# A change to a kernel

A Trainium2 kernel in Tile. Each change is traced through the code before it is run; then its result is given, and at the end why.

## The inputs

From the reference program:

~~~python
D_MODEL = 1024
BATCH = 1
SEQ = 256
DEPTH = 1
HEAD_DIM = 64
N_DIFF_HEADS = D_MODEL // 2 // (2 * HEAD_DIM)
DIFF_WIDTH = N_DIFF_HEADS * 2 * HEAD_DIM
N_DIL_HEADS = D_MODEL // 2 // HEAD_DIM
DIL_WIDTH = N_DIL_HEADS * HEAD_DIM
MIX_WIDTH = DIFF_WIDTH + DIL_WIDTH
DIL_PATTERNS = ((128, 1), (512, 4), (2048, 16))
N_BUCKETS = 32
REL_MAX_DIST = 1024
Q_BLOCK = 128
N_EXPERTS = 16
EC_K = 2
D_FF = 256 * ((8 * D_MODEL // 3 + 255) // 256)
NORM_EPS = 1e-6
SUBLN_EPS = 1e-5
NEG = -1e30
DEPTH_2 = 2
GRID_W = 64
CTX_LEN = 256
N_MIXERS = 3
ROPE_THETA = 10000.0
LN_EPS = 1e-5
RMS_EPS = 1e-6
D_FF_2 = 4 * D_MODEL
MLA_HEADS = 8
MLA_Q_RANK = 512
MLA_KV_RANK = 256
MLA_NOPE = 128
MLA_ROPE = 64
MLA_V = 128
NA_HEADS = 16
NA_HEAD_DIM = D_MODEL // NA_HEADS
NA_WIN_ROWS = 8
NA_WIN_COLS = 16
GQA_HEAD_DIM = 128
GQA_Q_HEADS = D_MODEL // GQA_HEAD_DIM
GQA_KV_HEADS = GQA_Q_HEADS // 4
GQA_GROUP = GQA_Q_HEADS // GQA_KV_HEADS
_drawn_inputs = setup_inputs
def setup_inputs(seed=0):
    out = dict(first_inputs(seed))
    for name, value in second_inputs(seed + 1).items():
        if name != "x":
            out[name + "_2"] = value
    return out
def setup_inputs(seed=0):
    import zlib
    import numpy as np
    out = dict(_drawn_inputs(seed))
    spreads = {}
    factors = {'lam_q1': 3.134,
     'lam_q2': 8.0,
     'subln_g': 4.225,
     'norm2_g': 3.586,
     'norm_f_g': 2.85,
     'mla_q_norm_2': 8.0,
     'mla_kv_norm_2': 8.0,
     'na_b_qkv_2': 8.0,
     'na_rpb_2': 8.0}
    for name, (base, spread) in spreads.items():
        noise = np.random.default_rng([zlib.crc32(name.encode()), seed]).standard_normal(out[name].shape)
        drawn = base * np.exp(spread * noise) if base else spread * noise
        out[name] = __import__('jax').numpy.asarray(drawn.astype(out[name].dtype))
    for name, factor in factors.items():
        out[name] = (out[name] * factor).astype(out[name].dtype)
    return out
~~~

## The kernel

This version passes the check below. Parts that the changes do not touch are left out, as marked.

~~~python
import math
from contextlib import ExitStack
import numpy as np
import concourse.bass as bass
import concourse.tile as tile
from concourse import mybir
F32 = mybir.dt.float32
F32R = mybir.dt.float32r
AF = mybir.ActivationFunctionType
OP = mybir.AluOpType
AX = mybir.AxisListType
PSUM = bass.MemoryType.PSUM
# ... lines 13 to 18 left out
FJ = FF // 4
# ... lines 20 to 22 left out
COLS = {}
# ... lines 24 to 45 left out
def shape_constants():
# ... lines 47 to 49 left out
    mult = (np.abs(d) <= 64).astype(int) + (d % 4 == 0) + (d % 16 == 0)
    add = np.zeros((12, 511), np.float32)
    add[4:] = np.where(mult > 0, np.log(np.maximum(mult, 1)), NEG).astype(np.float32)
# ... lines 53 to 90 left out
class Loader:
    def __init__(self, bufs):
        self.free = dict(bufs)
        self.items = []
        self.next = 0
# ... lines 96 to 98 left out
    def add(self, key, tag, fn):
        self.items.append((key, tag, fn))
    def pump(self):
        while self.next < len(self.items) and self.next != self.hold:
            key, tag, fn = self.items[self.next]
# ... lines 104 to 108 left out
            self.next += 1
# ... lines 110 to 117 left out
def pull(gen, n=1):
    for _ in range(n):
        next(gen, None)
def drain(gen):
    for _ in gen:
        pass
class Kernel:
# ... lines 125 to 138 left out
    def copy(self, out, in_):
        self.flip ^= 1
        if self.flip:
            self.nc.scalar.copy(out, in_)
        else:
            self.nc.vector.tensor_copy(out, in_)
# ... lines 145 to 163 left out
    def kp(self, w, r0, nk, c0, ncol):
        W = w.shape[-1]
        return bass.AP(tensor=w.tensor, offset=w.offset + r0 * W + c0,
# ... lines 167 to 170 left out
    def rstd(self, out, ssq, scale, eps):
        self.nc.scalar.activation(out, ssq, AF.Sqrt, bias=self.eps[eps], scale=scale)
        self.nc.vector.reciprocal(out, out)
# ... lines 174 to 181 left out
    def run(self):
        tc, nc = self.tc, self.nc
        with ExitStack() as es:
            self.const = es.enter_context(tc.tile_pool(name="const", bufs=1))
            self.dram = es.enter_context(tc.tile_pool(name="scratch", bufs=1, space=DRAM))
            self.psp = es.enter_context(tc.tile_pool(name="ps", bufs=1, space=PSUM))
            self.s8p = es.enter_context(tc.tile_pool(name="s8", bufs=5, side="right", reuse_waits="tile"))
            self.cwp = es.enter_context(tc.tile_pool(name="cw", bufs=4, side="right", reuse_waits="tile"))
            es.enter_context(tc.manual_schedule())
# ... lines 191 to 198 left out
    def pool(self, es, name, side=None):
        kw = {} if side is None else {"side": side}
        return es.enter_context(self.tc.tile_pool(name=name, bufs=1, reuse_waits="tile", **kw))
# ... lines 202 to 228 left out
    def weight_loads(self):
# ... lines 230 to 233 left out
        def add(key, shape, src, q):
# ... lines 235 to 240 left out
            if key[0] != "c":
                self.split_order.append(key)
# ... lines 243 to 283 left out
    def convert(self):
# ... lines 285 to 293 left out
        for nm in ("wh", "wl"):
            x = pool.tile([128, 2048], F32R, name=nm, tag=nm + str(s), bufs=1)
            parts.append(x[:, :n].rearrange("p (a b) -> p a b", a=n0))
        h = n0 // 2
        for s in (slice(0, h), slice(h, n0)):
            nc.scalar.copy(parts[0][:, s], t[:, s])
# ... lines 300 to 321 left out
    def ada(self, layer, pool, nbuf, loader, q, q2, vector=12):
# ... lines 323 to 337 left out
        o, _ = COLS["adab"]
        bcol = self.cols[:, o + 48 * layer:o + 48 * layer + 48]
        def collect(ch, m, rhs):
# ... lines 341 to 349 left out
            if ch in (5, 11):
                gates.append(ch)
        gates = []
        def gate_rows():
            while gates:
                ch = gates.pop()
# ... lines 356 to 364 left out
        last = None
        for ch in range(vector):
# ... lines 367 to 374 left out
            if last is not None:
                collect(*last)
            m = pool.tile([128, 512], F32, name="adam", tag="adam", bufs=1)
            self.copy(m, p)
            last = (ch, m, sel)
            if ch < 11:
                yield ch
        collect(*last)
        if vector == 12:
            gate_rows()
        for ch in range(vector, 12):
            m = pool.tile([128, 512], F32, name="adam", tag="adam", bufs=1)
            for h in range(2):
                t = loader.take(("a", ch, h))
                for g in range(4):
                    s = self.sc32[:, 4 * h + g, 0:1]
                    if h + g == 0:
                        nc.vector.tensor_scalar(m, t[:, g], s, None, op0=OP.mult)
                    else:
                        nc.vector.scalar_tensor_tensor(m, t[:, g], s, m, op0=OP.mult, op1=OP.add)
# ... lines 395 to 417 left out
    def front(self, es, right):
        tc, nc, a = self.tc, self.nc, self.a
        fw = es.enter_context(tc.tile_pool(name="fw", bufs=2))
        q = nc.gpsimd
        tbd = self.dram.tile([12, 511], F32, name="tbd")
        f1 = self.pool(es, "f1")
# ... lines 424 to 442 left out
        next(ag)
        x = self.x
        xn = self.s8([128, 2, D], "xn")
        st = f1.tile([128, 2, 2], F32, name="st")
# ... lines 447 to 449 left out
        nc.vector.tensor_tensor_reduce(xn[:, 1], x[:, 1], x[:, 1], 1.0, 0.0, op0=OP.mult, op1=OP.add,
# ... lines 451 to 453 left out
        nc.scalar.activation(xn[:, 0], x[:, 0], AF.Copy, scale=st[:, 0, 1:2])
        nc.vector.tensor_scalar(xn[:, 1], x[:, 1], st[:, 1, 1:2], None, op0=OP.mult)
# ... lines 456 to 479 left out
        n2, _ = COLS["norm2"]
# ... lines 481 to 483 left out
        def proj(i):
# ... lines 485 to 494 left out
            if part == 0:
                qt = fw.tile([128, 2, 256], F32, name="qtm", tag="qtm", bufs=1)
                nc.scalar.copy(qt, p)
                yield
                p = self.transpose_to(qt, 0, 2, "d", "qtr", self.tab("flip"))
                nc.vector.tensor_scalar(qk[g][:, h:h + 2], p, 0.125, None, op0=OP.mult)
            elif part == 1:
                nc.scalar.copy(qk[g][:, 4 + h:6 + h], p)
            else:
                c0 = g * 512 + (i % 2) * 256
                nc.scalar.copy(v[:, :, c0:c0 + 256], p)
# ... lines 506 to 508 left out
        def scores(t, qt, hs):
# ... lines 510 to 521 left out
            nc.vector.tensor_scalar(mx, mx, -1.0, None, op0=OP.mult)
            for j in range(2):
                nc.scalar.activation(e[:, j], e[:, j], AF.Exp, bias=mx[:, j:j + 1], accum_out=sm[:, j:j + 1])
            nc.vector.reciprocal(sm, sm)
            return e, sm
        def diff_a(h, qt):
            e, r = scores(h, qt, (h, h))
            nc.vector.tensor_scalar(e[:, 0], e[:, 0], r[:, 0:1], None, op0=OP.mult)
            nc.vector.tensor_scalar(e[:, 1], e[:, 1], r[:, 1:2], nlam, op0=OP.mult, op1=OP.mult)
            nc.gpsimd.tensor_add(e[:, 0], e[:, 0], e[:, 1])
            return e
        def turn(e, n, name):
            p = self.bank("d", [128, 2, 2, 128], name)
            for j in range(n):
                for kt in range(2):
                    nc.tensor.transpose(p[:, j, kt], e[:, j, kt * 128:kt * 128 + 128], self.tab("flip"))
            pt = fw.tile([128, 2, 2, 128], F32, name="pt", tag="pt")
            self.copy(pt[:, :n], p[:, :n])
            return pt
        def diff_b(h, qt, pt):
            po = self.bank("d", [128, 128], "dpv")
            for kt in range(2):
                nc.tensor.matmul(po, pt[:, 0, kt], v[:, kt, h * 128:h * 128 + 128], start=kt == 0, stop=kt == 1)
            oo = o[:, qt, h * 128:h * 128 + 128]
            nc.vector.tensor_copy(oo, po)
            jk = fw.tile([128, 128], F32, name="jk", tag="jk")
            nc.scalar.activation(jk, oo, AF.Square, accum_out=ossq[:, qt, h:h + 1])
        def dil_a(i, qt):
            e, r = scores(8 + i, qt, (4 + 2 * i, 5 + 2 * i))
            for j in range(2):
                nc.vector.tensor_scalar(e[:, j], e[:, j], r[:, j:j + 1], None, op0=OP.mult)
            return e
        def dil_b(i, qt, pt):
            po = self.bank("d", [128, 2, 64], "dpv2")
            for j in range(2):
                for kt in range(2):
                    c0 = 512 + (2 * i + j) * 64
                    nc.tensor.matmul(po[:, j], pt[:, j, kt], v[:, kt, c0:c0 + 64], start=kt == 0, stop=kt == 1)
            c0 = 512 + 2 * i * 64
            self.copy(o[:, qt, c0:c0 + 128], po.rearrange("p a b -> p (a b)"))
        g = proj(0)
        next(g)
# ... lines 564 to 566 left out
        next(g2)
# ... lines 568 to 570 left out
        for i in range(2):
            nc.vector.tensor_tensor_reduce(lj, lv[:, 2 * i], lv[:, 2 * i + 1], 1.0, 0.0, op0=OP.mult,
# ... lines 573 to 581 left out
        units = [("diff", h, qt) for h in range(4) for qt in range(2)]
        units += [("dil", i, qt) for i in range(4) for qt in range(2)]
# ... lines 584 to 589 left out
        for n in range(len(units) + 2):
            if n < len(units):
                kind, i, qt = units[n]
                pend.append((kind, i, qt, (diff_a if kind == "diff" else dil_a)(i, qt)))
            done = pend.pop(0) if n >= 2 else None
            if done:
                kind, i, qt, e = done
                pt = turn(e, 1 if kind == "diff" else 2, "dt")
            g = proj(fill[n]) if n in fill else iter(())
            next(g, None)
            if n % 2 or n >= 12:
                pull(ag)
            if done:
                (diff_b if kind == "diff" else dil_b)(i, qt, pt)
# ... lines 604 to 608 left out
            if n == 15:
                self.rstd(or_, ossq, 1.0 / 128, 1e-5)
                for t in range(2):
                    for h in range(4):
                        oo = o[:, t, h * 128:h * 128 + 128]
                        nc.vector.tensor_scalar(oo, oo, or_[:, t, h:h + 1], 1.0 - lam_init, op0=OP.mult, op1=OP.mult)
# ... lines 615 to 619 left out
        py = [self.pair("pyf") for tt in range(2)]
        for i, _ in enumerate(self.proj_out([("f", "wout", i) for i in range(4)], oT, True, py)):
# ... lines 622 to 635 left out
        for tt in range(2):
            for k in range(0, 8, 4):
                pt = self.bank("d", [128, 4, 128], "trp3")
                for j in range(4):
                    nc.tensor.transpose(pt[:, j], x[:, tt, (k + j) * 128:(k + j + 1) * 128], self.ident)
                if k == 0:
                    nc.scalar.copy(x1T[:, k:k + 4, tt * 128:tt * 128 + 128], pt)
                else:
                    nc.vector.tensor_copy(x1T[:, k:k + 4, tt * 128:tt * 128 + 128], pt)
# ... lines 645 to 652 left out
        nc.vector.scalar_tensor_tensor(nm, nm, -1.0, st[:, :, 1], op0=OP.mult, op1=OP.mult)
        for tt in range(2):
            nc.scalar.activation(aff[:, tt], p[:, tt], AF.Exp, bias=nm[:, tt:tt + 1], scale=st[:, tt, 1:2],
                                 accum_out=rs[:, tt:tt + 1])
        nc.vector.reciprocal(rs, rs)
        for tt in range(2):
            nc.vector.tensor_scalar(aff[:, tt], aff[:, tt], rs[:, tt:tt + 1], None, op0=OP.mult)
        xs = [self.s8([128, 2, D], "xn2" + n, F32R) for n in "hl"]
        for tt in range(2):
            nc.scalar.activation(xn[:, tt], x[:, tt], AF.Copy, scale=st[:, tt, 1:2])
            nc.scalar.copy(xs[0][:, tt], xn[:, tt])
# ... lines 664 to 671 left out
        for _ in range(CAP // 8):
# ... lines 673 to 715 left out
    def expert_loads(self, right):
# ... lines 717 to 720 left out
        def tile_(name):
            p = eg[le.next // 3 % 2]
# ... lines 723 to 754 left out
    def experts(self, es, right, xs, oh, slots):
        tc, nc, a = self.tc, self.nc, self.a
        le = self.le
        xp = self.pool(es, "xe")
        self.load_tabs(1, xp, nc.gpsimd)
        xeT = xp.tile([128, 8, NE * CAP], F32, name="xeT")
        def gather(k):
# ... lines 762 to 767 left out
            if k % 2:
                nc.vector.tensor_scalar(xeT[:, k], p, self.col("norm2", k), None, op0=OP.mult)
            else:
                nc.scalar.activation(xeT[:, k], p, AF.Copy, scale=self.col("norm2", k))
        ew = self.pool(es, "ew")
        self.sw = self.rows = self.pool(es, "sw")
# ... lines 774 to 776 left out
        for e in range(NE):
            ps = {n: self.pair("eg" + n[2:3]) for n in ("w_gate", "w_up")}
            if e == 0:
                gather(0)
            for k in range(8):
# ... lines 782 to 785 left out
                for n in ("w_gate", "w_up"):
                    w = le.take((n, e, k))
                    for h in range(2):
                        for j in range(4):
                            c0 = j * FJ + h * 352
                            nc.tensor.matmul(ps[n][h][32 * j:32 * j + 32, :352],
                                             xeT[:, k, e * CAP:(e + 1) * CAP], w[:, c0:c0 + 352],
# ... lines 793 to 795 left out
                while got < want:
                    got += 1
                    next(ctx, None)
# ... lines 799 to 802 left out
            for h in range(2):
                nc.scalar.activation(h2[:, h], ps["w_gate"][h][:, :352], AF.Silu)
                nc.vector.tensor_mul(h2[:, h], h2[:, h], ps["w_up"][h][:, :352])
# ... lines 806 to 810 left out
            nc.scalar.copy(hT[:, :4], p)
# ... lines 812 to 820 left out
            nc.vector.tensor_scalar(sg, self.tab("iota"), self.idxg[:, e, 0:1], self.idxg[:, e, 1:2],
                                    op0=OP.is_equal, op1=OP.mult)
            py = [self.bank("d", [128, 512], "ey%d" % h) for h in range(2)]
            for i in range(6):
                for jj in range(2 if i < 5 else 1):
# ... lines 826 to 833 left out
                    if le.next == len(le.items) and self.lw.hold:
# ... lines 835 to 837 left out
            nc.scalar.copy(ye[:, :512], py[0])
# ... lines 839 to 847 left out
    def put(self, op, sl, src, scale=None, bias=None):
        nc = self.nc
        if len(op) == 1:
            o = op[0][sl]
            if scale is None:
                self.copy(o, src)
            elif bias is None:
                nc.vector.tensor_scalar(o, src, scale, None, op0=OP.mult)
            else:
                nc.vector.tensor_scalar(o, src, scale, bias, op0=OP.mult, op1=OP.add)
# ... lines 858 to 860 left out
        if scale is not None:
            nc.scalar.activation(hi, src, AF.Copy, scale=scale)
            nc.vector.scalar_tensor_tensor(lo, src, scale, hi.bitcast(F32), op0=OP.mult, op1=OP.subtract)
        else:
            nc.scalar.copy(hi, src)
            nc.vector.tensor_sub(lo, src, hi.bitcast(F32))
    def put_steps(self, op, sl, src):
        if len(op) == 1:
            self.copy(op[0][sl], src)
            yield
            return
        self.nc.scalar.copy(op[0][sl], src)
# ... lines 873 to 880 left out
    def modulate(self, op, src, name, tag, act=False):
        t = self.cm[name]
        for k in range(0, 8, 2):
            p = self.transpose_to(src, k, 2, tag, "mtr")
            for j in range(2):
                sc, sh = t[:, 0, k + j:k + j + 1], t[:, 1, k + j:k + j + 1]
                if act:
                    self.nc.scalar.activation(op[0][:, k + j], p[:, j], AF.Identity, bias=sh, scale=sc)
# ... lines 889 to 891 left out
    def modulate_x(self, op, x, name, tt, between=None):
# ... lines 893 to 897 left out
        for k in range(0, 8, 4):
            p.append(self.bank("d", [128, 4, 128], "mtx"))
            for j in range(4):
                nc.tensor.transpose(p[-1][:, j], x[:, tt, (k + j) * 128:(k + j + 1) * 128], self.ident)
        def full(k, act):
            f = self.tw.tile([128, 2, 128], F32, name="full", tag="full", bufs=3)
            for j in (k, k + 1):
                sc, sh = t[:, 0, j:j + 1], t[:, 1, j:j + 1]
                if act:
                    nc.scalar.activation(f[:, j - k], p[j // 4][:, j % 4], AF.Identity, bias=sh, scale=sc)
                else:
                    nc.vector.tensor_scalar(f[:, j - k], p[j // 4][:, j % 4], sc, sh, op0=OP.mult, op1=OP.add)
            return f
        def high(k, act, f):
            h = hi[:, k:k + 2, ts]
            nc.scalar.copy(h, f) if act else nc.vector.tensor_copy(h, f)
# ... lines 914 to 930 left out
    def layer_norm(self, x, acc, g):
        nc = self.nc
        st = [self.rows.tile([128, 2, 6], F32, name="bst%d" % tt, tag="bst%d" % tt, bufs=1) for tt in range(2)]
        mv = [self.rows.tile([128, 4], F32, name="bmv%d" % tt, tag="bmv%d" % tt, bufs=1) for tt in range(2)]
        def step(tt, hf):
# ... lines 936 to 938 left out
            nc.vector.scalar_tensor_tensor(z, z, ALPHA, y, op0=OP.mult, op1=OP.add)
# ... lines 940 to 943 left out
    def deviation(self, mv):
        self.nc.scalar.activation(mv[:, 2:3], mv[:, 1:2], AF.Sqrt, bias=self.eps[1e-5])
        self.nc.vector.reciprocal(mv[:, 2:3], mv[:, 2:3])
    def normalise(self, x, mv, tt):
        nc = self.nc
        self.deviation(mv)
        if tt == 0:
            nc.vector.scalar_tensor_tensor(mv[:, 3:4], mv[:, 0:1], -1.0, mv[:, 2:3], op0=OP.mult, op1=OP.mult)
            nc.scalar.activation(x[:, tt], x[:, tt], AF.Identity, bias=mv[:, 3:4], scale=mv[:, 2:3])
        else:
            nc.vector.tensor_scalar(x[:, tt], x[:, tt], mv[:, 0:1], mv[:, 2:3], op0=OP.subtract, op1=OP.mult)
# ... lines 955 to 971 left out
    def rank_norm(self, p, n, dst):
        nc = self.nc
        st = self.sw.tile([128, 2], F32, name="rnst", tag="rnst", bufs=4)
        nc.scalar.activation(dst, p, AF.Square, accum_out=st[:, 0:1])
        self.rstd(st[:, 1:2], st[:, 0:1], 1.0 / n, 1e-6)
        nc.vector.tensor_scalar(dst, p, st[:, 1:2], None, op0=OP.mult)
    def mla(self, who, hT, kT, vv, kp, split, ql, mk_oT, ebuf):
# ... lines 979 to 984 left out
        for tt in range(2):
# ... lines 986 to 989 left out
            if tt == 1:
                for _, f in ws:
# ... lines 992 to 996 left out
        for tt in range(2):
# ... lines 998 to 1003 left out
            if tt == 1:
                for _, f in ws:
# ... lines 1006 to 1016 left out
        def rotated_keys():
# ... lines 1018 to 1024 left out
            nc.scalar.copy(kp, p)
# ... lines 1026 to 1028 left out
        for i in range(2):
            wu, f = self.weight((w, "ukv", i), split)
            for h2 in range(2):
                p = self.bank("d", [128, 2, 256], "pkn")
                for u in range(2):
                    for kk in range(2):
                        c0 = (2 * h2 + u) * 256
                        self.mm(p[:, u], [t[:, kk, c0:c0 + 128] for t in wu], [t[:, kk] for t in ckT],
                                kk == 0, kk == 1)
                h = 4 * i + 2 * h2
                self.copy(kT[:, h:h + 2], p)
            yield
            for tt in range(2):
# ... lines 1042 to 1045 left out
                self.copy(vv[:, tt, i * 512:(i + 1) * 512], p.rearrange("p a b -> p (a b)"))
# ... lines 1047 to 1054 left out
        keys = [(kT, kp, vv)]
        if who == 0:
            kpc = sw.tile([128, 256], F32R, name="kpc2")
            nc.scalar.copy(kpc, self.kpc)
# ... lines 1059 to 1063 left out
        scale = 192.0 ** -0.5
        qq = {}
        def query_a(hp):
# ... lines 1067 to 1073 left out
            nc.scalar.copy(qn, p)
# ... lines 1075 to 1093 left out
        def query_c(hp):
            qn, qr = qq[hp]
            if who == 0:
# ... lines 1097 to 1102 left out
                nc.scalar.copy(qp[0], p)
# ... lines 1104 to 1112 left out
        def score(n, hp, qt, qn, qp):
            if who == 0:
                ps = self.pair("msc")
            else:
                ps = [self.bank("d", [128, nk], "msc%d" % u) for u in range(2)]
            qs = slice(qt * 128, qt * 128 + 128)
            for i, (kt_, kp_, _) in enumerate(keys):
                ks = slice(i * 256, i * 256 + 256)
                for u in range(2):
                    nc.tensor.matmul(ps[u][:, ks], qn[:, u, qs], kt_[:, 2 * hp + u], start=True, stop=False)
                for u in range(2):
                    if who == 0:
                        nc.tensor.matmul(ps[u][:, ks], qp[0][:, u, qs], kp_, start=False, stop=False)
                        nc.tensor.matmul(ps[u][:, ks], qp[1][:64, u, qs], kp_[:64], start=False, stop=True)
                    else:
                        nc.tensor.matmul(ps[u][:, ks], qp[64 * u:64 * u + 64, qs], kp_[64 * u:64 * u + 64, :],
# ... lines 1129 to 1131 left out
            for u in range(2):
                nc.vector.tensor_reduce(st[:, u:u + 1], ps[u], axis=AX.X, op=OP.max)
            nc.vector.tensor_scalar(st[:, 0:2], st[:, 0:2], -scale, None, op0=OP.mult)
            for u in range(2):
                nc.scalar.activation(e[:, u], ps[u], AF.Exp, bias=st[:, u:u + 1], scale=scale,
                                     accum_out=st[:, 2 + u:3 + u])
            return e, st
        def divide(e, st):
            nc.vector.reciprocal(st[:, 2:4], st[:, 2:4])
            nc.scalar.activation(e[:, 0], e[:, 0], AF.Copy, scale=st[:, 2:3])
            nc.vector.tensor_scalar(e[:, 1], e[:, 1], st[:, 3:4], None, op0=OP.mult)
        def turn(e):
            pts = []
            for u in range(2):
                p = self.bank("d", [128, nt, 128], "mpt")
                for kt in range(nt):
                    nc.tensor.transpose(p[:, kt], e[:, u, kt * 128:kt * 128 + 128], self.ident)
                pt = sw.tile([128, nt, 128], F32, name="mptS", tag="mptS", bufs=2)
                if u == 0:
                    nc.scalar.copy(pt, p)
                else:
                    nc.vector.tensor_copy(pt, p)
                pts.append(pt)
            return pts
        def value(hp, qt, pts):
            po = self.bank("c", [128, 2, 128], "mpo")
            for u in range(2):
                h = 2 * hp + u
                for kt in range(nt):
                    nc.tensor.matmul(po[:, u], keys[kt // 2][2][:, kt % 2, h * 128:h * 128 + 128], pts[u][:, kt],
                                     start=kt == 0, stop=kt == nt - 1)
            return self.put_steps(oT, (slice(None), slice(2 * hp, 2 * hp + 2), slice(qt * 128, qt * 128 + 128)), po)
# ... lines 1164 to 1170 left out
        units = [(hp, qt) for hp in range(4) for qt in range(2)]
        es = {}
        store = iter(())
        for n in range(len(units) + 2):
            pts = None
            if n >= 2:
                pts = turn(es.pop(n - 2)[0])
            next(store, None)
# ... lines 1179 to 1182 left out
            if n >= 1 and n - 1 in es:
                divide(*es[n - 1])
            if n < len(units):
                hp, qt = units[n]
                es[n] = score(n, hp, qt, *qq[hp])
            drain(store)
            if n % 2 and n < 7:
                query_b(n // 2 + 1)
            if n >= 2:
                store = value(*units[n - 2], pts)
            yield
        drain(store)
    def resid_norm(self, x, ys, layer, which, who, g):
        nc = self.nc
        st = self.rows.tile([128, 2, 2, 6], F32, name="bst", tag="bst", bufs=1)
        mv = self.rows.tile([128, 2, 2], F32, name="bmv", tag="bmv", bufs=1)
        r = self.rows.tile([128, 2], F32, name="brs", tag="brs", bufs=1)
        for tt in range(2):
            y = ys[tt]
            z = x[:, tt].rearrange("p (a b) -> p a b", a=2)
            for hf in range(2):
                gs = g(hf)
                nc.vector.tensor_mul(y[hf], y[hf], gs)
                nc.vector.scalar_tensor_tensor(z[:, hf], z[:, hf], ALPHA, y[hf], op0=OP.mult, op1=OP.add)
# ... lines 1207 to 1209 left out
            nc.vector.reciprocal(r[:, tt:tt + 1], r[:, tt:tt + 1])
            nc.vector.tensor_scalar(x[:, tt], x[:, tt], mv[:, tt, 0:1], r[:, tt:tt + 1],
                                    op0=OP.subtract, op1=OP.mult)
            yield
    def row(self, src, off, n, bufs):
        t = self.rows.tile([128, n], F32, name="row", tag="row", bufs=bufs)
        self.nc.gpsimd.dma_start(t, self.row_bcast(src, off, n))
        return t
    def affine(self, x, gname, bname, layer, n, bufs):
        nc = self.nc
        for c0 in range(0, D, n):
            s = slice(c0, c0 + n)
            for nm, op in ((gname, OP.mult), (bname, OP.add)):
                t = self.row(self.a[nm], layer * D + c0, n, bufs)
                nc.gpsimd.tensor_tensor(x[:, :, s], x[:, :, s], t[:, None, :].to_broadcast([128, 2, n]), op=op)
    def mlp(self, who, layer, hT, split, acc, done=None, late=2):
        nc = self.nc
        w = "xc"[who]
        def hidden(c):
# ... lines 1229 to 1239 left out
            if not split:
                h = self.sw.tile([128, 2, 256], F32, name="hs", tag="mptS", bufs=2)
                nc.vector.scalar_tensor_tensor(h, p, 0.0, u, op0=OP.max, op1=OP.mult)
# ... lines 1243 to 1245 left out
            nc.vector.scalar_tensor_tensor(u, p, 0.0, u, op0=OP.max, op1=OP.mult)
            nc.scalar.copy(hs[0], u)
# ... lines 1248 to 1281 left out
        if late == 2:
            for hn in hidden(15):
                yield
            hs.append(hn)
        for c in range(whole, 16):
            ws.append(self.weight((w, "w2", layer, c), split))
# ... lines 1288 to 1291 left out
        for tt in range(2):
            for hf in range(2):
# ... lines 1294 to 1296 left out
                if tt + hf == 2:
                    for _, f in ws:
# ... lines 1299 to 1301 left out
    def proj_out(self, keys, oT, split, ys, done=None):
        if split:
# ... lines 1304 to 1316 left out
            for tt in range(2):
                for hf in range(2):
                    for i in range(2):
                        part(2 + i, tt, hf, ws[i])
                    if tt + hf == 2:
                        for _, f in ws:
# ... lines 1323 to 1328 left out
        for tt in range(2):
            for hf in range(2):
# ... lines 1331 to 1335 left out
                if tt == 1 and hf == 1:
                    for _, f in ws:
# ... lines 1338 to 1369 left out
    def ctx_stream(self):
# ... lines 1371 to 1379 left out
        def mk():
            oT.append(s8([128, 8, 256], "oT"))
# ... lines 1382 to 1385 left out
        py = {}
# ... lines 1387 to 1389 left out
                    py[tt, hf] = self.bank("c", [128, 512], "pyc")
                return py[tt, hf]
            return fn
        class Y:
            def __init__(s, tt):
                s.tt = tt
            def __getitem__(s, hf):
                return py[s.tt, hf]
        g = [self.row(self.modrow[0], (2 + 0) * 1024 + hf * 512, 512, 2) for hf in range(2)]
        rn = self.resid_norm(x, [Y(0), Y(1)], 0, 0, 1, lambda hf: g[hf])
        for tt in self.proj_out([("c", "mwo", i) for i in range(4)], oT, False,
                                [[bank(tt, hf) for hf in range(2)] for tt in range(2)]):
            if tt is not None:
                next(rn)
            yield
        drain(rn)
        hT = self.fm(8, False, None, "hcT2")
        yield from self.modulate(hT, x, "c0m", "c")
        self.affine(x, "ln1_g", "ln1_b", 0, 512, 2)
        self.debug("ca0", x)
        yield
        acc = s8([128, 2, D], "accc")
        yield from self.mlp(1, 0, hT, False, acc)
        g2 = [self.row(self.modrow[0], (2 + 1) * 1024 + hf * 512, 512, 2) for hf in range(2)]
        yield from self.resid_norm(x, [acc[:, tt].rearrange("p (a b) -> a p b", a=2) for tt in range(2)], 0, 1, 1,
                                   lambda hf: g2[hf])
        self.ctx2 = self.dram.tile([128, 2, D], F32, name="ctx2")
        nc.gpsimd.dma_start(self.ctx2, x)
        yield
    def filler(self):
        nc = self.nc
        lf = Loader({"a": 2})
        ag = self.ada(1, self.fp, 2, lf, nc.gpsimd, nc.gpsimd, ADA_VECTOR)
        next(ag)
        lf.pump()
        yield
        c2 = None
        for ch in ag:
            if ch == 4:
                self.modulation("c1a", 1, (0, 1), 1, "l2g0", "l2b0")
                self.modulation("x1a", 1, (0, 1), 0, "l2g0", "l2b0")
            if ch == ADA_VECTOR and c2 is None:
                c2 = self.s8([128, 2, D], "c2")
                nc.scalar.dma_start(c2, self.ctx2)
            yield
        self.modulation("x1m", 1, (3, 4), 0, "l1g1", "l1b1")
        self.hcT = [self.fp.tile([128, 8, 256], F32R, name="hcT" + n, tag="adaw", bufs=2) for n in "hl"]
        t = self.cm["c1a"]
        for k in range(0, 8, 2):
            p = self.transpose_to(c2, k, 2, "c", "mtr")
            for j in (k, k + 1):
                f = self.tw.tile([128, 256], F32, name="fullc", tag="full", bufs=3)
                nc.scalar.activation(f, p[:, j - k], AF.Identity, bias=t[:, 1, j:j + 1], scale=t[:, 0, j:j + 1])
                nc.scalar.copy(self.hcT[0][:, j], f)
                nc.gpsimd.tensor_sub(self.hcT[1][:, j], f, self.hcT[0][:, j].bitcast(F32))
            yield
    def na_attention(self, q, kvc, kvx):
        nc = self.nc
        rt = self.rtab
        W = 127
        bb = []
        bias = {}
        def new_bias(pool, **kw):
            b = pool.tile([128, 2, 14, 64], F32, name="nbias%d" % len(bb), **kw)
            nc.gpsimd.memset(b[:, :, 0:4], 0.0)
            nc.gpsimd.memset(b[:, :, 10:14], 0.0)
            bb.append(b)
            load_bias(len(bb) - 1)
        def load_bias(i):
            t = bb[i % 3]
            for s in range(2):
                for j in range(2):
                    nc.gpsimd.dma_start(t[64 * s:64 * s + 64, j, 4:10],
                                        bass.AP(tensor=rt.tensor,
                                                offset=rt.offset + (2 * i + j) * 15 * W + (5 - s) * W,
                                                ap=[[1, 64], [W, 6], [1, 64]]))
            m = self.tab("namask")
            nc.gpsimd.tensor_add(t[:, :, 4:10], t[:, :, 4:10],
                                 m[:, None, None, :].to_broadcast([128, 2, 6, 64]))
            bias[i] = t
# ... lines 1470 to 1476 stand in the diff
            ps = self.pair("nsc")
            qs = slice(qt * 128, qt * 128 + 128)
            for m, (kk, _) in enumerate(order(qt)):
                for j in range(2):
                    own = slice(64 * j, 64 * j + 64)
                    self.mm(ps[j][:, m * 256:m * 256 + 256], [t[own, qs] for t in q(i)], [t[own] for t in kk(i)],
                            True, True)
            e = es_[:, n % 2]
            st = pool.tile([128, 4], F32, name="nst", tag="nst", bufs=4)
            r0 = 6 if qt == 0 else 0
            for j in range(2):
                b = bias[i][:, j, r0:r0 + 8].rearrange("p a b -> p (a b)")
# ... lines 1489 to 1521 stand in the diff
        new_bias(self.fp, tag="adaw", bufs=2)
        yield
# ... lines 1524 to 1539 stand in the diff
        drain(store)
    def tail(self, es):
        tc, nc, a = self.tc, self.nc, self.a
        self.tw = self.pool(es, "tw")
        wa = self.pool(es, "wa", "right")
        ef = es.enter_context(ExitStack())
        self.fp = self.pool(ef, "fp", "right")
        e0 = es.enter_context(ExitStack())
        self.set_slots([self.pool(e0, "wb", "right"), wa, self.tw])
        fill = self.filler()
        next(fill)
        x = self.x
        st = self.tw.tile([128, 2, 2], F32, name="tst", tag="tst")
        with ExitStack() as e1:
            self.sw = self.pool(e1, "mlaw")
            for tt in range(2):
                jk = self.sw.tile([128, D], F32, name="tjk", tag="tjk", bufs=1)
                nc.scalar.activation(jk, x[:, tt], AF.Square, accum_out=st[:, tt, 0:1])
                self.rstd(st[:, tt, 1:2], st[:, tt, 0:1], 1.0 / D, 1e-6)
                nc.vector.tensor_scalar(x[:, tt], x[:, tt], st[:, tt, 1:2], None, op0=OP.mult)
            hT = self.fm(8, True, "f", "hT")
            for tt in range(2):
                self.convert()
                self.modulate_x(hT, x, "x0a", tt)
            t = self.sw.tile([128, D], F32, name="nrow", tag="tjk", bufs=1)
            nc.gpsimd.dma_start(t, self.row_bcast(a["norm_f_g"], 0, D))
            nc.gpsimd.tensor_mul(x, x, t[:, None, :].to_broadcast([128, 2, D]))
            self.debug("xf", x)
            kT, v = self.s8([128, 8, 256], "kTx"), self.s8([128, 2, D], "vx")
            kp = self.sw.tile([128, 256], F32R, name="kpx", tag="kpx")
            ql = self.sw.tile([128, 2, 512], F32, name="ql", tag="tjk", bufs=1)
            eb = self.s8([128, 2, 2, 512], "meb")
            oT = []
            def mk():
                oT.extend(self.fm(8, True, "f", "oT"))
                return oT
            n = 0
            for _ in self.mla(0, hT, kT, v, kp, True, ql, mk, lambda n: eb[:, n % 2]):
                n += 1
                if n in MLA_PULLS:
                    self.ada_tag = "c" if n < 15 else "d"
                    pull(fill)
                    self.ada_tag = "c"
        def new_acc():
            return [self.pair("accx") for tt in range(2)]
        def rows(layer, which, gn):
            return (self.row(self.modrow[layer], which * 1024, 1024, 2),
                    self.row(a[gn], layer * D, 1024, 2))
        def norm(acc, rows):
            mv, step = self.layer_norm(x, acc, rows[0])
            def done(tt, hf):
                step(tt, hf)
                if (tt, hf) == (0, 1):
                    self.normalise(x, mv[0], 0)
            return mv[1], done
        def nothing():
            pass
        def finish(mv, layer, name, gn, bn, before, between):
            hT = self.fm(8, True, "f", "hTx")
            bn = self.row(a[bn], layer * D, 1024, 2)
            before()
            self.modulate_x(hT, x, name, 0, lambda: self.normalise(x, mv, 1))
            between()
            self.modulate_x(hT, x, name, 1)
            for t, op in ((gn, OP.mult), (bn, OP.add)):
                nc.gpsimd.tensor_tensor(x, x, t[:, None, :].to_broadcast([128, 2, D]), op=op)
            return hT
        self.rows = self.pool(es, "rows")
        self.vbias = self.tw.tile([128, D], F32, name="vbias", tag="t4h", bufs=1)
        nc.gpsimd.dma_start(self.vbias, self.row_bcast(a["na_b_qkv"], 2048, D))
        acc = new_acc()
        r = rows(0, 0, "ln1_g")
        mv, done = norm(acc, r)
        for i, _ in enumerate(self.proj_out([("x", "mwo", i) for i in range(4)], oT, True, acc, done)):
            pull(fill, PROJ_PULLS[i])
        hT = finish(mv, 0, "x0m", r[1], "ln1_b", nothing, lambda: pull(fill))
        self.debug("xa0", x)
        with ExitStack() as e1:
            self.sw = self.pool(e1, "mlpw")
            acc = new_acc()
            r = rows(0, 1, "ln2_g")
            mv, done = norm(acc, r)
            n = 0
            for _ in self.mlp(0, 0, hT, True, acc, done, 1):
# ... lines 1624 to 1636 left out
            o, _ = COLS["bqkv"]
            nc.vector.tensor_scalar(self.bq, self.cols[:, o:o + 8], 0.125, None, op0=OP.mult)
# ... lines 1639 to 1642 left out
            def qt(t):
                if t % 4 == 0 and len(ql) == t // 4:
                    n = "lh"[t // 4]
                    ql.append(self.tw.tile([128, 4, 256], F32R, name="ql" + n, tag="t4" + n, bufs=1))
# ... lines 1647 to 1654 left out
        with ExitStack() as e1:
# ... lines 1656 to 1659 left out
            next(att)
# ... lines 1661 to 1666 left out
            for i in range(4):
                g = self.na_proj(*self.weight(("x", "qkv", 0, i), True), 0, i, hT, qt, "d")
                next(g)
                drain(prev)
                next(g)
# ... lines 1672 to 1681 left out
        r = rows(1, 0, "ln1_g")
        mv, done = norm(acc, r)
        drain(self.proj_out([("x", "nwo", i) for i in range(4)], oT, True, acc, done))
        with ExitStack() as e1:
# ... lines 1686 to 1692 left out
            g = self.row(self.modrow[1], 1024, 1024, 2)
            mv, step = self.layer_norm(x, acc, g)
            def store(q, tt, hf):
                s = slice(hf * 512, hf * 512 + 512)
                q.dma_start(a["out"][tt * 128:tt * 128 + 128, s], x[:, tt, s])
            def last(tt, hf):
# ... lines 1699 to 1705 left out
                for hf in range(2):
                    s = slice(hf * 512, hf * 512 + 512)
                    z = x[:, tt, s]
                    if tt == 0:
                        nc.gpsimd.tensor_mul(z, z, lg[:, s])
                        nc.gpsimd.tensor_add(z, z, lb[:, s])
                        store(nc.gpsimd, tt, hf)
                    else:
                        nc.vector.scalar_tensor_tensor(z, z, mv[1][:, 0:1], lg[:, s], op0=OP.subtract, op1=OP.mult)
                        nc.vector.scalar_tensor_tensor(z, z, mv[1][:, 2:3], lb[:, s], op0=OP.mult, op1=OP.add)
                        store(nc.sync, tt, hf)
            drain(self.mlp(0, 1, hT, True, acc, last))
# ... lines 1718 to 1762 left out
~~~

## The check

Each version is built for the chip and then run in the instruction-level simulator with its race detector on. The run must end, and the outputs must be finite and agree with the reference within bounds. A version can fail by a data race, a semaphore race, a deadlock, NaN or inf, wrong values, a read of memory that it has not written, or a refusal by the build. The simulator fills memory that was never written with NaN and refuses most reads of bytes that still belong to an earlier tile. Tile gives a tile its slot at its first write; tiles of one tag take their slots in the order in which the code first writes them, while other ready work may be reordered; a deadlock over slots is found when the kernel is built.

## Change 1, to the kernel above

~~~diff
--- before.py
+++ after.py
@@ -1470,7 +1470,7 @@
         for i in range(2):
             new_bias(self.sw)
         oT, pool = yield
-        pts_ = self.rows.tile([128, 2, 4, 128], F32, name="npt", tag="row", bufs=2)
+        pts = [self.rows.tile([128, 2, 4, 128], F32, name="npt", tag="row", bufs=2) for _ in range(2)]
         def order(qt):
             return [kvx, kvc] if qt == 0 else [kvc, kvx]
         def score(n, i, qt):
@@ -1489,33 +1489,25 @@
                 nc.vector.tensor_tensor_reduce(e[:, j], ps[j], b, 1.0, -3e38, op0=OP.add, op1=OP.max,
                                                accum_out=st[:, j:j + 1])
             nc.vector.tensor_scalar(st[:, 0:2], st[:, 0:2], -1.0, None, op0=OP.mult)
+            return e, st
+        def power(e, st):
             for j in range(2):
                 nc.scalar.activation(e[:, j], e[:, j], AF.Exp, bias=st[:, j:j + 1], accum_out=st[:, 2 + j:3 + j])
-            return e, st
-        def divide(e, st):
-            nc.vector.reciprocal(st[:, 2:4], st[:, 2:4])
-            nc.scalar.activation(e[:, 0], e[:, 0], AF.Copy, scale=st[:, 2:3])
-            nc.vector.tensor_scalar(e[:, 1], e[:, 1], st[:, 3:4], None, op0=OP.mult)
         def turn(e):
-            pts = []
+            ps = []
             for j in range(2):
                 p = self.bank("d", [128, 4, 128], "npt")
                 for kt in range(4):
                     nc.tensor.transpose(p[:, kt], e[:, j, kt * 128:kt * 128 + 128], self.tab("flip64"))
-                pt = pts_[:, j]
-                if j == 0:
-                    nc.scalar.copy(pt, p)
-                else:
-                    nc.vector.tensor_copy(pt, p)
-                pts.append(pt)
-            return pts
+                ps.append(p)
+            return ps
         def value(i, qt, pts):
             po = self.bank("c", [128, 128], "npo")
             for kt in range(4):
                 vv = order(qt)[kt // 2][1]
                 for j in range(2):
                     c0 = (2 * i + j) * 64
-                    nc.tensor.matmul(po[64 * j:64 * j + 64, :], vv[:, kt % 2, c0:c0 + 64], pts[j][:, kt],
+                    nc.tensor.matmul(po[64 * j:64 * j + 64, :], vv[:, kt % 2, c0:c0 + 64], pts[:, j, kt],
                                      start=kt == 0, stop=kt == 3, skip_group_check=True)
             return self.put_steps(oT, (slice(None), i, slice(qt * 128, qt * 128 + 128)), po)
         es_ = self.fp.tile([128, 2, 2, 512], F32, name="nes", tag="adaw", bufs=2)
@@ -1524,16 +1516,27 @@
         units = [(i, qt) for i in range(8) for qt in range(2)]
         es = {}
         store = iter(())
-        for n in range(len(units) + 2):
-            pts = turn(es.pop(n - 2)[0]) if n >= 2 else None
-            next(store, None)
-            if n >= 1 and n - 1 in es:
-                divide(*es[n - 1])
+        for n in range(len(units) + 3):
+            last = es.get(n - 1)
+            if last:
+                nc.vector.reciprocal(last[1][:, 2:4], last[1][:, 2:4])
+            turned = turn(es[n - 2][0]) if n - 2 in es else None
             if n < len(units):
                 es[n] = score(n, *units[n])
+            if turned:
+                nc.scalar.copy(pts[n % 2][:, 0], turned[0])
+            next(store, None)
+            if last:
+                e, st = last
+                nc.scalar.activation(e[:, 0], e[:, 0], AF.Copy, scale=st[:, 2:3])
+                nc.vector.tensor_scalar(e[:, 1], e[:, 1], st[:, 3:4], None, op0=OP.mult)
+            if n < len(units):
+                power(*es[n])
+            if turned:
+                nc.vector.tensor_copy(pts[n % 2][:, 1], turned[1])
             drain(store)
-            if n >= 2:
-                store = value(*units[n - 2], pts)
+            if n >= 3:
+                store = value(*units[n - 3], pts[(n - 1) % 2])
             if n % 2 and n // 2 + 3 < 8:
                 load_bias(n // 2 + 3)
             yield
~~~

### Trace

1. The diff in order.
   - `pts_`, one tile [128,2,4,128] F32 of tag "row", becomes a list `pts` of two such tiles. The tag keeps `bufs=2`.
   - `score` now ends after the negated maximum. The Exp loop moves to `power(e, st)`, and `divide` is removed.
   - `turn` returns its two "d" PSUM tiles and copies neither.
   - `value` indexes `pts[:, j, kt]` instead of `pts[j][:, kt]`.
   - The loop runs `len(units) + 3` = 19 trips instead of 18. Reciprocal, scaling and the two evacuations stand inline, and `value` lags by three units.

2. Python names. Inside `value`, `pts` is the parameter, one tile, and `pts[:, j, kt]` is [128,128], the operand shape used before. In the loop `pts[n % 2][:, 0]` is [128,4,128], the shape of `turned[0]`. `last` is a tuple or None and `turned` a list or None, so both truth tests are sound. The loop's `e, st = last` rebinds generator locals, while `score`, `power` and `turn` use their own locals or parameters. `ps` inside `turn` is local too. No name is missing.

3. First trips of the loop.
   - n=0: `es.get(-1)` is None and `-2 in es` is false. `score(0)` writes `es_[:,0]`, then `power` writes its Exp and `st[:,2:4]`.
   - n=1: `last` is unit 0. The reciprocal acts on `st[:,2:4]`, which `power` wrote at n=0. `score(1)` writes `es_[:,1]`. Unit 0 is scaled, ACT on half 0 and DVE on half 1. Then comes `power(1)`.
   - n=2: unit 1's reciprocal is issued. `turn` transposes scaled unit 0 from `es_[:,0]`, then `score(2)` overwrites that half. Evacuations go to `pts[0]`.
   - n=3: `turn` takes unit 1 and evacuates to `pts[1]`. `value(units[0], pts[(3-1)%2])` reads `pts[0]`, which holds unit 0.

   The arithmetic per unit is unchanged: maximum, negation, Exp with sum, reciprocal, scale, transpose.

4. A middle trip, n=8. `turn` reads unit 6 from `es_[:,0]`, and `score(8)` writes the same half afterwards. Could DVE overwrite before PE has read? The transposes come first in the code and both go through tile `es_`, so the write-after-read wait is Tile's. The copies fill `pts[0]`. Its previous content, unit 4, was read by `value(units[4], pts[(7-1)%2])` at n=7, again earlier in the code. `value` at n=8 reads `pts[1]`, unit 5, filled at n=7. Parity holds.

5. Last trips.
   - n=15: `score(15)` is issued and `turn` takes unit 13.
   - n=16: `last` is unit 15, which is scaled. `turn` takes unit 14 into `pts[0]`, and `value` takes unit 13 from `pts[1]`.
   - n=17: `es.get(16)` is None. `turn` takes unit 15 into `pts[1]`, and `value` takes unit 14 from `pts[0]`.
   - n=18: `14+2` is long past and `16 in es` is false, so `turned` is None. `value(units[15], pts[(18-1)%2])` reads `pts[1]`.

   The closing `drain(store)` stores the last result. All 16 units reach oT once.

6. Does the accumulator reach its reader in time? `power` issues ACT with `accum_out=st[:, 2 + j:3 + j]` at n. DVE's reciprocal on the same tile comes at n+1, and ACT's Copy with `scale=st[:, 2:3]` comes after that. The Trainium skill's VectorE page warns that a same-engine read-after-write needs a semaphore. DVE does have such a pair, the reciprocal and the scalar operand `st[:, 3:4]`. Both are tile accesses outside any critical section, so Tile sets the wait. `st` has 4 slots and a life of two trips. At n=4 the fifth tile needs the first, last read at n=1. Closed.

7. Tag "row". The new tile's 4096 bytes per partition equal a `rows` tile of 1024 F32, so neither slot size nor count grows. Can the second tile starve another? `pts[0]` is first written at n=2 and `pts[1]` at n=3. The earlier rows of `finish` end in its gpsimd `tensor_tensor`. The next printed takers are `r = rows(1, 0, "ln1_g")`, after the attention block, and the last reads of `pts` are at n=17 and n=18. For the printed takers the slots free in order. Lines 1661-1666 and 1672-1681 are left out, so a row tile held there cannot be excluded.

8. PSUM. `turn` now holds two "d" banks through `score`, and one of them through `power`. How many "d" banks exist? `modulate_x` keeps two "d" tiles before reading either, and `experts` keeps `py` as two "d" banks, so at least two. Between `turn` and the last evacuation the loop takes only `self.pair("nsc")`, and `value` takes "c" after both evacuations. The next `turn` follows the readers of both banks. Inside the generator there is no cycle.

9. Interleaving with the caller. `na_proj(..., hT, qt, "d")` also uses "d" and is itself a generator kept as `prev`. If it kept a "d" tile unread across a pull of `att`, `turn` would have to live on one free bank, and the copy from `turned[0]` would have to free it for `turned[1]`. Does it keep one? The body of `na_proj` and the pull sites are left out. Nothing printed shows a live "d" tile at a pull, so this remains a possibility only.

10. Queue cycles. At trip n, PE has transposes, score matmuls, then value matmuls. ACT has the copy from `turned[0]`, the store step, the scale and Exp. DVE has the reciprocal, the reduces and the negation of `score`, the scale, the copy from `turned[1]` and the last part of the store, from `drain(store)`. Each wait points to an instruction earlier in the code: the ACT copy waits for this trip's transposes and last trip's value, and value waits for both copies. No wait points forward.

11. The store generator. `next(store)` and `drain(store)` both precede the new `value`, so one "c" tile of this stream is live at a time, as `po` needs. At n=3 `store` is still the empty iterator, and `next(gen, None)` form is used. Closed.

12. Bias tiles. At n=1 `load_bias(3)` rewrites `bb[0]`, last read by `score(1)` earlier in the same trip. At n=9 `load_bias(7)` rewrites `bb[1]`, read by units 8 and 9 (i=4), also earlier. Lag in `value` does not touch bias.

13. The extra yield. The loop yields 19 times where it yielded 18. The old final `drain(store)` already stood after the last yield, so the caller had to exhaust the generator. A drain adapts, while an exact count would drop the last store. The pull lines are left out.

14. Bank collisions and operands. `turned[0]` is read by ACT and `turned[1]` by DVE, in different banks. The skill's PSUM page makes any two engines on one bank and quadrant at once an error, and Tile serializes same-bank pairs of two engines within a tile. The evacuations go from PSUM to F32 SBUF, which is legal on both engines, and gpsimd gains no PSUM operand.

15. Weighing. No certain fault appears. The riskiest new access is holding both "d" banks across `score`. It is closed inside the generator by `nc.vector.tensor_copy(pts[n % 2][:, 1], turned[1])` before the yield, and left open only toward the unseen `na_proj`. A slot deadlock there ranks first among the possible faults, then a row slot held in unseen lines, then a counted pull. The forecast is a pass.

Verdict before the run: it passes the check (chance of passing: 77 in 100).

### Result

The version passed the check.

## Why change 1 passed

A near version produced NaN or inf:

~~~text
NonfiniteError: bst0_13053 has 512 nonfinite elements, 33.33333333333333%
~~~

From that version to this one:

~~~diff
--- before.py
+++ after.py
@@ -1521,7 +1521,7 @@
             if last:
                 nc.vector.reciprocal(last[1][:, 2:4], last[1][:, 2:4])
+            turned = turn(es[n - 2][0]) if n - 2 in es else None
             if n < len(units):
                 es[n] = score(n, *units[n])
-            turned = turn(es[n - 2][0]) if n - 2 in es else None
             if turned:
                 nc.scalar.copy(pts[n % 2][:, 0], turned[0])
~~~

The easiest break is the reuse of `es_[:, n % 2]`. Unit n writes the same half that unit n-2 occupies, and the transposes of unit n-2 share a trip with `score(n)`, as they did before the change. What keeps it right is that `turned = turn(es[n - 2][0])` stands before `es[n] = score(n, *units[n])`. The deciding rule comes from the language and the code: Tile orders accesses to a tile by their order in the code. PE therefore reads first, and the DVE write waits.

The near version swaps the two. At n=2, `score(2)` overwrites scaled unit 0, and `turn` then transposes unit 2's raw biased scores, before `power` has taken their Exp. Tile orders this faithfully, so no race is reported. The values are wrong.

The message names `bst0` with 512 nonfinite elements, a third of 128 × 2 × 6 = 1536. Likely the raw scores still hold a huge mask term such as `NEG`, the product with v stays finite, and its square overflows in the layer-norm statistics. The mask table and the statistics call are left out, so that last link is not pinned.

The other links hold too: `value` reads `pts[(n - 1) % 2]`, filled one trip earlier, and 19 trips deliver all 16 units.

On a chip. No chip run of this version is shown, and a pass in the simulator leaves that open.

The trace in hindsight. The forecast was right. Step 4 decided it, with step 3: the transposes precede the overwrite of the same half of `es_`, and the `pts` parity holds. Recounted: 4096 bytes per `pts` tile, the fifth `st` tile at n=4, `load_bias(7)` into `bb[1]` at n=9, last `pts` reads at n=17 and n=18.

Steps 7, 9 and 13 rested on left-out lines. The pass settles their doubts for this build: no slot deadlock from two "d" banks against `na_proj` or from "row", and no pull count that loses the last store. Step 15 ranked the two "d" banks as riskiest. The near version shows that the order of `turn` and `score` was the nearer danger.

To carry over. When a software-pipelined loop is reordered over a buffer indexed by parity, check that the last read of unit n-2 still stands in the code before unit n's write to the same half. Tile orders the accesses as written and reports no race when that order is wrong.
